# A change to a kernel

A Trainium2 kernel in Tile. Each change is traced through the code before it is run; then its result is given, and at the end why.

## The inputs

From the reference program:

~~~python
D_MODEL = 1024
BATCH = 1
SEQ = 512
DEPTH = 2
N_MEM = 256
HEAD_DIM = 64
ROPE_DIM = HEAD_DIM // 4
ROPE_THETA = 500000.0
RMS_EPS = 1e-6
N_TOK_HEADS = 12
N_MEM_HEADS = 4
MIX_WIDTH = (N_TOK_HEADS + N_MEM_HEADS) * HEAD_DIM
MEM_Q = N_MEM_HEADS * HEAD_DIM
D_FF = ((8 * D_MODEL // 3 + 255) // 256) * 256
Q_BLOCK = 128
DSA_KV_RANK = 128
DSA_NOPE = HEAD_DIM - ROPE_DIM
IDX_HEADS = 8
IDX_DIM = 64
DSA_TOPK_MAX = 256
DSA_COLS = [N_TOK_HEADS * HEAD_DIM, DSA_KV_RANK, ROPE_DIM,
            IDX_HEADS * IDX_DIM, IDX_DIM, IDX_HEADS, MEM_Q]
NSA_GROUPS = 2
NSA_HPG = N_TOK_HEADS // NSA_GROUPS
CMP_LEN = 32
CMP_STRIDE = 16
CMP_HIDDEN = 128
SLC_LEN = 64
SLC_TOP_MAX = 16
WIN = 512
NSA_Q_BLOCK = 64
FORCE_SCORE = 1e9
NSA_KV = NSA_GROUPS * HEAD_DIM
NSA_COLS = [N_TOK_HEADS * HEAD_DIM, NSA_KV, NSA_KV, NSA_KV, NSA_KV, NSA_KV, NSA_KV,
            N_TOK_HEADS * 3, MEM_Q]
N_A = (DEPTH + 1) // 2
N_B = DEPTH // 2
N_MIXERS = 2
N_GLA_LAYERS = (DEPTH + 1) // 2
def setup_inputs(seed=0):
    out = dict(first_inputs(seed))
    for name, value in second_inputs(seed + 1).items():
        if name != "x":
            out[name + "_2"] = value
    return out
def setup_inputs(seed=0):
    import zlib
    import numpy as np
    out = dict(_drawn_inputs(seed))
    spreads = {}
    factors = {'mem_norm': 8.0,
     'dsa_ckv_norm': 4.453,
     'nsa_cmp_pos_k': 64.0,
     'gla_b_gate_up_2': 8.0,
     'swa_sinks_2': 8.0,
     'ffn_norm': 3.913,
     'nsa_cmp_pos_v': 5.606,
     'nsa_cmp_k_w1': 4.038,
     'nsa_cmp_k_w2': 3.84}
    for name, (base, spread) in spreads.items():
        noise = np.random.default_rng([zlib.crc32(name.encode()), seed]).standard_normal(out[name].shape)
        drawn = base * np.exp(spread * noise) if base else spread * noise
        out[name] = __import__('jax').numpy.asarray(drawn.astype(out[name].dtype))
    for name, factor in factors.items():
        out[name] = (out[name] * factor).astype(out[name].dtype)
    return out
~~~

## The kernel

This version passes the check below. Parts that the changes do not touch are left out, as marked.

~~~python
import functools
from contextlib import ExitStack
import numpy as np
import concourse.bass as bass
import concourse.tile as tile
from concourse import mybir
from concourse._compat import with_exitstack
F32 = mybir.dt.float32
F32R = mybir.dt.float32r
AF = mybir.ActivationFunctionType
ALU = mybir.AluOpType
AX = mybir.AxisListType
P = 128
S = 512
D = 1024
KC = 8
NB = 4
EPS = 1e-6
NEG = -1.0e30
SCALE = 0.125
FF1 = 22
FF2 = 32
C_ID = 0
C_BIAS = 128
C_SWA = 640
C_COS = 896
C_SIN = 960
C_CMPB = 1024
C_CMPM = 1152
C_LCUM = 1280
C_END = 1408
NBLK = 27
NW = 3
ALL = slice(0, S)
HALVES = (slice(0, 256), slice(256, 512))
G_ATTN, G_MEM, G_FFN, G_FIN, G_MIXPRE, G_MIXPOST, G_MLPPRE, G_MLPPOST = 0, 2, 4, 6, 7, 9, 11, 13
G_BOUT = 15
G_BIN = 16
def _consts():
    c = np.zeros((P, C_END), np.float32)
    r = np.arange(P)
    c[:, C_ID:C_ID + P] = np.eye(P, dtype=np.float32)
    c[:, C_BIAS + 384:C_BIAS + 512] = np.where(r[None, :] <= r[:, None], 0.0, NEG)
    c[:, C_SWA:C_SWA + P] = np.where(r[None, :] > r[:, None], 0.0, NEG)
    c[:, C_SWA + P:C_SWA + 2 * P] = np.where(r[None, :] <= r[:, None], 0.0, NEG)
    inv = 500000.0 ** (-np.arange(0, 16, 2, dtype=np.float64) / 16)
    ang = np.arange(S, dtype=np.float64)[:, None] * inv[None, :]
    cos, sin = np.cos(ang).astype(np.float32), np.sin(ang).astype(np.float32)
    cc = np.concatenate([cos, cos], 1).reshape(NB, P, 16).transpose(1, 0, 2)
    ss = np.concatenate([-sin, sin], 1).reshape(NB, P, 16).transpose(1, 0, 2)
    c[:, C_COS:C_COS + 64] = cc.reshape(P, 64)
    c[:, C_SIN:C_SIN + 64] = ss.reshape(P, 64)
    tok = np.arange(S).reshape(NB, P).T
    n = np.arange(32)
    ok = (n * 16 + 31)[None, None, :] <= tok[:, :, None]
    ok = ok & (n < 31)[None, None, :]
    c[:, C_CMPB:C_CMPB + 128] = np.where(ok, 0.0, NEG).reshape(P, 128)
    c[:, C_CMPM:C_CMPM + 128] = ok.astype(np.float32).reshape(P, 128)
    same = (r[:, None] // 64) == (r[None, :] // 64)
    c[:, C_LCUM:C_LCUM + P] = np.where(same & (r[:, None] <= r[None, :]), 1.0 / 16.0, 0.0)
    return c
def run(fs):
    for f in fs:
        f()
def steps(tasks, offsets):
    def step(n):
        for i in reversed(range(len(offsets))):
            if 0 <= n - offsets[i] < len(tasks):
                tasks[n - offsets[i]][i]()
    return [functools.partial(step, n) for n in range(len(tasks) + offsets[-1])]
def mesh(a, b):
    out = []
    weave([functools.partial(out.append, f) for f in a], ([functools.partial(out.append, f) for f in b], 0, 1))
    return out
def weave(main, *fills):
    n, at = len(main), [0] * len(fills)
    for i, f in enumerate(main):
        f()
        for j, (fs, a, b) in enumerate(fills):
            while at[j] < len(fs) and (i + 1 - a * n) * len(fs) >= (at[j] + 1) * (b - a) * n:
                fs[at[j]]()
                at[j] += 1
    for j, (fs, a, b) in enumerate(fills):
        run(fs[at[j]:])
class Core:
    def __init__(self, ctx, tc, a):
        self.tc, self.nc, self.a = tc, tc.nc, a
        self.T, self.V, self.A, self.G = tc.nc.tensor, tc.nc.vector, tc.nc.scalar, tc.nc.gpsimd
        mk = lambda name, bufs, **k: ctx.enter_context(tc.tile_pool(name=name, bufs=bufs, **k))
        self.cp = mk("cp", 1)
        self.bp = mk("bp", NBLK)
        self.wp = mk("wp", 4)
        self.sp = mk("sp", 2)
        self.pp = mk("pp", 4, space=bass.MemoryType.PSUM)
        self.n, self.np, self.nm, self.more, self.evacs, self.wcut = 0, False, 0, None, "AAV", 1024
    def uid(self, s):
        self.n += 1
        return f"{s}_{self.n}"
    def blk(self, shape, dt, name):
        return self.bp.tile(list(shape), dt, tag="blk", name=self.uid(name))
    def pair(self, name):
        return self.blk([P, 2, S], F32R, name)
    def sm(self, shape, tag, bufs, dt=F32):
        return self.sp.tile(list(shape), dt, tag=tag, name=self.uid(tag), bufs=bufs)
    def lt(self, shape, tag, bufs, dt=F32):
        return self.lp.tile(list(shape), dt, tag=tag, name=self.uid(tag), bufs=bufs)
    def t2(self, shape=(P, S), dt=F32):
        return self.sm(shape, "t2", 3, dt)
    def t4(self, shape=(P, S), dt=F32):
        return self.sm(shape, "sm_s", 6, dt)
    def fd(self, shape=(P, S), dt=F32):
        return self.sm(shape, "fd", 2, dt)
    def t1(self, shape=(P, 256), dt=F32):
        return self.sm(shape, "t1", 4, dt)
    def psum(self, tag, dt=F32):
        if tag == "any":
            self.np = not self.np
            tag = "ps" if self.np else "tr"
        if tag == self.more:
            self.nm += 1
            if self.nm % (2 if tag == "acc" else 3) == 0:
                tag = "more"
        return self.pp.tile([P, 512], dt, tag=tag, name=self.uid(tag), bufs=1 if tag in ("acc", "more") else 2)
    def ps(self):
        self.np = not self.np
        return self.psum("ps" if self.np else "tr")
    def gm(self):
        return self.psum("gm")
    def acc(self):
        return self.psum("acc")
    def lo(self, out, src, hi, eng=None):
        (eng or self.V).tensor_tensor(out, src, hi.bitcast(F32), ALU.subtract)
    def split(self, src, hi, lo, eng=None):
        self.A.activation(hi, src, AF.Copy)
        self.lo(lo, src, hi, eng)
    def wraw(self):
        return self.wp.tile([P, 1024], F32, tag="raw", name=self.uid("raw"), bufs=3)
    def wunit(self, src, n=1024, eng=None):
        raw = self.wraw()
        hi, lo = (self.wp.tile([P, 1024], F32R, tag=t, name=self.uid(t), bufs=NW) for t in ("whi", "wlo"))
        self.nc.sync.dma_start(raw[:, :n], src)
        self.A.activation(hi[:, :n], raw[:, :n], AF.Copy)
        w = 256 if eng is self.G else self.wcut
        for a in range(0, n, w):
            s = slice(a, min(a + w, n))
            self.lo(lo[:, s], raw[:, s], hi[:, s], eng)
        return hi, lo
    def mm3(self, out, l, r, start, stop):
        mm = self.T.matmul
        mm(out, l[0], r[0], start=start, stop=False)
        mm(out, l[0], r[1], start=False, stop=False)
        mm(out, l[1], r[0], start=False, stop=stop)
    def sums(self, srcs, sl=ALL, scale=None, eng=None):
        into = self.sm([P, S], "rb", 3), self.sm([P, S], "rb", 3)
        self.sums_in(srcs, sl, into, 0, len(srcs), scale, eng)
        return self.sums_out(sl, into)
    def sums_in(self, srcs, sl, into, c0, n, scale=None, eng=None):
        acc, last = into
        for c, x in enumerate(srcs, c0):
            kw = {} if scale is None else {"scale": scale(c)}
            o = acc if c == 0 else last if c == n - 1 else self.t2()
            self.A.activation(o[:, sl], x, AF.Square, **kw)
            if 0 < c < n - 1:
                (eng or self.G).tensor_tensor(acc[:, sl], acc[:, sl], o[:, sl], ALU.add)
    def sums_out(self, sl, into):
        acc, last = into
        ps = self.gm()
        for b in range(sl.start // P, sl.stop // P):
            t = slice(b * P, (b + 1) * P)
            self.T.matmul(ps[:, b:b + 1], acc[:, t], self.ones[:, 0:1], start=True, stop=False)
            self.T.matmul(ps[:, b:b + 1], last[:, t], self.ones[:, 0:1], start=False, stop=True)
        return ps[:, sl.start // P:sl.stop // P]
    def rsqrt(self, v, n):
        s = self.sm([P, 16], "rs_s", 2)
        y = self.sm([P, 16], "rsq", 6)
        t = self.sm([P, 16], "rs_t", 2)
        self.A.activation(s[:, :n], v, AF.Sqrt)
        self.V.reciprocal(y[:, :n], s[:, :n])
        self.V.tensor_tensor(t[:, :n], v, y[:, :n], ALU.mult)
        self.V.tensor_tensor(t[:, :n], t[:, :n], y[:, :n], ALU.mult)
        self.V.tensor_scalar(t[:, :n], t[:, :n], -0.5, 1.5, ALU.mult, ALU.add)
        self.V.tensor_tensor(y[:, :n], y[:, :n], t[:, :n], ALU.mult)
        return y[:, :n]
    def meanv(self, ssum, n, dim, mul=None):
        v = self.sm([P, 16], "mv", 4)[:, :n]
        if mul is None:
            self.V.tensor_scalar(v, ssum, 1.0 / dim, EPS, ALU.mult, ALU.add)
        else:
            self.V.scalar_tensor_tensor(v, ssum, 1.0 / dim, mul, ALU.mult, ALU.mult)
            self.V.tensor_scalar(v, v, EPS, None, ALU.add)
        return v
    def rms(self, srcs, sl=ALL, dim=D, eng=None):
        n = (sl.stop - sl.start) // P
        return self.rsqrt(self.meanv(self.sums(srcs, sl, eng=eng), n, dim), n)
    def bcast(self, y, nb=NB, out=None):
        n = nb * P
        dg = self.t2()
        self.V.tensor_tensor(dg[:, :n].rearrange("p (b t) -> p b t", t=P),
                             self.ident[:, None, :].to_broadcast([P, nb, P]),
                             y[:, :, None].to_broadcast([P, nb, P]), ALU.mult)
        ps = self.gm()
        self.T.matmul(ps[:, :n], self.ones, dg[:, :n], start=True, stop=True)
        if out is None:
            out = self.sm([P, S], "rb", 3)[:, :n]
        self.A.activation(out, ps[:, :n], AF.Copy)
        return out
    def act_of(self, gain, sl=ALL, into=None):
        out = into or [self.pair("act") for _ in range(KC)]
        run(self.act_steps(gain, sl, out))
        return out
    def act_steps(self, gain, sl, out):
        return [lambda c=c: self.scaled(gain, sl, c, out[c][:, 0, sl], out[c][:, 1, sl]) for c in range(KC)]
    def act_half(self, gain, sl):
        ts = [self.blk([P, 2, 2, 256], F32R, "ah") for _ in range(4)]
        out = [(ts[c // 2][:, c % 2, 0], ts[c // 2][:, c % 2, 1]) for c in range(KC)]
        for c, o in enumerate(out):
            self.scaled(gain, sl, c, *o)
        return out
    def scaled(self, gain, sl, c, hi, lo):
        self.A.activation(hi, self.x[:, c, sl], AF.Copy, scale=gain(c))
        self.V.scalar_tensor_tensor(lo, self.x[:, c, sl], gain(c), hi.bitcast(F32), ALU.mult, ALU.subtract)
    def xs(self, sl=ALL):
        return [self.x[:, c, sl] for c in range(KC)]
    def gain(self, col, c):
        return self.gains[:, col * KC + c:col * KC + c + 1]
    def gainf(self, col):
        return lambda c: self.gain(col, c)
    def part(self, x, sl):
        return (x[0][:, sl], x[1][:, sl]) if isinstance(x, tuple) else (x[:, 0, sl], x[:, 1, sl])
    def gemm_fm(self, act, ws, outs, sl=ALL, order=range(KC)):
        order = list(order)
        for k in order:
            for w, ps in zip(ws, outs):
                l = tuple(x[:, k * P:(k + 1) * P] for x in w)
                self.mm3(ps, l, self.part(act[k], sl), k == order[0], k == order[-1])
    def tm_weights(self, src, width, eng=None):
        out = []
        for k0, nk in ((0, 3), (3, 3), (6, 2)) if width > 256 else ((0, 4), (4, 4)):
            w = self.wunit(src[:, k0 * width:(k0 + nk) * width], nk * width, eng)
            out += [tuple(x[:, j * width:(j + 1) * width] for x in w) for j in range(nk)]
        return out
    def tm_steps(self, act, src, width, evac, tags=("gm",) * 4, eng=None, nb=NB):
        box = {}
        def load():
            box["w"] = self.tm_weights(src, width, eng)
        def block(b):
            o = self.psum(tags[b])
            for k in range(KC):
                t = slice(b * P, (b + 1) * P)
                self.mm3(o[:, :width], self.part(act[k], t), box["w"][k], k == 0, k == KC - 1)
            evac(b, o)
        return [load] + [lambda b=b: block(b) for b in range(nb)]
    def tm_outer(self, act, ws, width):
        ps = [self.ps() for _ in range(NB)]
        for k in range(KC):
            for b, o in enumerate(ps):
                t = slice(b * P, (b + 1) * P)
                self.mm3(o[:, :width], self.part(act[k], t), ws[k], k == 0, k == KC - 1)
        return ps
    def tr4(self, srcs, tag="gm"):
        ps = self.psum(tag, F32R)
        for j, x in enumerate(srcs):
            self.T.transpose(ps[:, j * P:(j + 1) * P], x, self.identr)
        return ps.bitcast(F32)
    def stack_steps(self, jobs, tag="gm", eng=None, hi="A"):
        def task(*job):
            v = {}
            b, dst = job[-2:]
            def s0():
                src = job[0][:] if len(job) == 3 else job[0][job[1]][:, b]
                v["st"] = st = self.t2([P, 4, 2, 64], F32R)
                src4 = src.rearrange("p (h d) -> p h d", d=64)
                if hi == "A":
                    self.A.activation(st[:, :, 0], src4, AF.Copy)
                else:
                    self.V.tensor_copy(st[:, :, 0], src4)
                self.lo(st[:, :, 1], src4, st[:, :, 0], eng)
            def s1():
                v["ps"] = self.tr4([v["st"][:, j].rearrange("p a d -> p (a d)") for j in range(4)], tag)
            def s2():
                i = v["ps"].rearrange("p (h t) -> p h t", h=4)
                t = slice(b * P, (b + 1) * P)
                for e in range(2):
                    self.A.activation(dst[e][:, :, t], i[:, 2 * e:2 * e + 2], AF.Copy)
            return s0, s1, s2
        return steps([task(*j) for j in jobs], (0, 1, 2))
    def k_stack(self, src, out):
        sh, sl = self.t2([P, NB, 2, 64], F32R), self.t2([P, NB, 2, 64], F32R)
        src = src[:, :, None, :].to_broadcast([P, NB, 2, 64])
        self.A.activation(sh, src, AF.Copy)
        self.lo(sl, src, sh)
        for i, st in enumerate((sh, sl)):
            ps = self.tr4([st[:, b].rearrange("p a d -> p (a d)") for b in range(NB)])
            if i:
                self.V.tensor_copy(out[:, i], ps)
            else:
                self.A.activation(out[:, i], ps, AF.Copy)
    def rope(self, x, nh, eng=None, b0=0):
        e, nb = eng or self.G, x.shape[1]
        wide = lambda t, n: t[:, b0:b0 + nb, None, :].to_broadcast([P, nb, nh, n])
        t, u = (self.t1([P, nb, nh, 16]) for _ in range(2))
        e.tensor_tensor(t, x[:, :, :, 0:16], wide(self.cos, 16), ALU.mult)
        e.tensor_tensor(u[:, :, :, 0:8], x[:, :, :, 8:16], wide(self.sin[:, :, 0:8], 8), ALU.mult)
        e.tensor_tensor(u[:, :, :, 8:16], x[:, :, :, 0:8], wide(self.sin[:, :, 8:16], 8), ALU.mult)
        e.tensor_tensor(x[:, :, :, 0:16], t, u, ALU.add)
    def scores(self, q, b, k, n, out, k0=0):
        t = slice(b * P, (b + 1) * P)
        self.T.matmul(out, q[:, t], k[0][:, k0:k0 + n], start=True, stop=False)
        self.T.matmul(out, q[:, t], k[1][:, k0:k0 + n], start=False, stop=True)
    def softmax(self, sc, p, bias, m, z):
        self.V.tensor_tensor_reduce(p, sc, bias, -SCALE, 3.0e38, ALU.add, ALU.min, accum_out=m)
        self.A.activation(p, p, AF.Exp, bias=m, scale=-1.0, accum_out=z)
    def normalize(self, p, r, gate=None, eng="V"):
        if eng == "V":
            if gate is None:
                self.V.tensor_scalar(p, p, r, None, ALU.mult)
            else:
                self.V.tensor_scalar(p, p, r, gate, ALU.mult, ALU.mult)
            return
        if gate is not None:
            self.G.tensor_tensor(r, r, gate, ALU.mult)
        if eng == "A":
            self.A.activation(p, p, AF.Copy, scale=r)
        else:
            self.G.tensor_tensor(p, p, r.to_broadcast([P, p.shape[-1]]), ALU.mult)
    def transposes(self, p, n):
        ps = self.psum("tr")
        for c in range(n // P):
            s = slice(c * P, (c + 1) * P)
            self.T.transpose(ps[:, s], p[:, s], self.ident)
        return ps
    def causal_tasks(self, qk, half, biases, gate, done, last, engs):
        v = {}
        def task(blocks):
            w, nb = {}, len(blocks)
            n = sum(b + 1 for b in blocks) * P
            end = blocks[-1] == 2 * half + 1
            cols = [slice(0, n)] if nb == 1 else [slice(0, P), slice(P, n)]
            def scores():
                w["sc"] = sc = self.psum("ps")
                for b, s in zip(blocks, cols):
                    self.scores(*qk(b), (b + 1) * P, sc[:, s])
            def softmax():
                w["p"] = self.t4()
                w["z"] = self.sm([P, 2], "sm_z", 6)
                m = self.sm([P, 2], "sm_m", 4)
                for i, (b, s) in enumerate(zip(blocks, cols)):
                    self.softmax(w["sc"][:, s], w["p"][:, s], biases[b], m[:, i:i + 1], w["z"][:, i:i + 1])
            def norm():
                r = self.sm([P, 2], "nm_r", 6)
                self.V.reciprocal(r[:, :nb], w["z"][:, :nb])
                for i, (b, s) in enumerate(zip(blocks, cols)):
                    self.normalize(w["p"][:, s], r[:, i:i + 1], None if gate is None else gate(b), engs[b])
            def trans():
                w["ps"] = self.transposes(w["p"], n)
            def evac():
                if half == 0:
                    v["buf"] = o = self.blk([P, 384], F32, "pt")
                    i = w["ps"][:, :n]
                else:
                    if not end:
                        v["buf"] = self.blk([P, 4, 256], F32, "pt")
                    b, = blocks
                    o = v["buf"][:, :b + 1, (b - 2) * P:(b - 1) * P]
                    i = w["ps"][:, :n].rearrange("p (c t) -> p c t", t=P)
                self.pt_copy(o, i)
            def s3():
                if end:
                    done(v["buf"])
            def s4():
                if end and last is not None:
                    last()
            return scores, softmax, norm, trans, evac, s3, s4
        return [task((2, )), task((3, ))] if half else [task((0, 1))]
    OFFS = (0, 1, 2, 4, 5, 6, 7)
    def pt_copy(self, o, i):
        e = self.evacs[self.nev % len(self.evacs)]
        self.nev += 1
        if e == "A":
            self.A.activation(o, i, AF.Copy)
        else:
            self.V.tensor_copy(o, i)
    def pv(self, acc, parts, start, stop):
        n = len(parts)
        for i, (v, p, t0) in enumerate(parts):
            for e in range(2):
                self.T.matmul(acc[e * 64:e * 64 + 64, t0:t0 + p[e].shape[-1]], v[e], p[e],
                              start=start and i == 0, stop=stop and i == n - 1)
    def causal_parts(self, half, vals, ps):
        if half == 0:
            return [((vals(c),) * 2, [p[:, s] for p in ps], c * P) for c, s in enumerate((slice(0, 256), slice(256, 384)))]
        return [((vals(c),) * 2, [p[:, c, t:] for p in ps], t) for c, t in enumerate((0, 0, 0, P))]
    def cat_pair(self, cat, j, pair, sl=ALL):
        self.split(pair, cat[j][:, 0, sl], cat[j][:, 1, sl])
    def mem_steps(self, layer, out):
        first = not hasattr(self, "mr")
        if first:
            self.mr, self.mrb = self.cp.tile([P, 2], F32, name="mr"), self.cp.tile([P, 256], F32, name="mrb")
        act, kts, vts = [], out.setdefault("k", []), out.setdefault("v", [])
        def load(i):
            raw = self.wraw().rearrange("p (c t) -> p c t", c=4)
            hi, lo = (self.blk([P, 4, 256], F32R, "ma") for _ in range(2))
            self.nc.sync.dma_start(raw, self.a["memT"][:, 4 * i:4 * i + 4])
            if first:
                self.sums_in([raw[:, c] for c in range(4)], slice(0, 256), sq, 4 * i, KC)
            for c in range(4):
                g = self.gain(G_MEM + layer, 4 * i + c)
                self.A.activation(hi[:, c], raw[:, c], AF.Copy, scale=g)
                self.V.scalar_tensor_tensor(lo[:, c], raw[:, c], g, hi[:, c].bitcast(F32), ALU.mult, ALU.subtract)
                act.append((hi[:, c], lo[:, c]))
        def stats():
            sl = slice(0, 256)
            r = self.rsqrt(self.meanv(self.sums_out(sl, sq), 2, D), 2)
            self.V.tensor_copy(self.mr, r)
            self.bcast(self.mr, 2, self.mrb)
        sq = first and (self.sm([P, S], "rb", 3), self.sm([P, S], "rb", 3))
        def keys(u):
            w = self.wunit(self.a["w_memk"][layer, u], 1024, self.G)
# ... lines 419 to 446 left out
    def mem_tasks(self, kv, cat, half):
        tasks = []
        for j in range(2):
            accs, buf = {}, {}
            tasks += [self.mem_task(kv, cat, j, half, i, accs, buf) for i in range(2)]
        return tasks
    def mem_task(self, kv, cat, j, half, i, accs, buf):
        w = {}
        b = 2 * half + i
        def s0():
            w["sc"] = sc = self.psum("ps")
            for e in range(2):
                kt = kv["k"][j]
                self.scores(cat[6 + j][:, e], b, (kt[:, 0, e], kt[:, 1, e]), 256, sc[:, e * 256:e * 256 + 256])
        def softmax():
            sc = w["sc"]
            m = self.sm([P, 2], "mm_m", 4)
            w["z"] = z = self.sm([P, 2], "mm_z", 6)
            self.V.tensor_reduce(m, sc.rearrange("p (h k) -> p h k", h=2), AX.X, ALU.max)
            self.V.tensor_scalar(m, m, -SCALE, None, ALU.mult)
            w["p"] = p = self.t4()
            for e in range(2):
                self.A.activation(p[:, e * 256:e * 256 + 256], sc[:, e * 256:e * 256 + 256], AF.Exp,
                                  bias=m[:, e:e + 1], scale=SCALE, accum_out=z[:, e:e + 1])
        def norm():
            r = self.sm([P, 2], "nm_r", 6)
            self.V.reciprocal(r, w["z"])
            for e in range(2):
                self.normalize(w["p"][:, e * 256:e * 256 + 256], r[:, e:e + 1], None, "VG"[e])
        def trans():
            w["ps"] = self.transposes(w["p"], 512)
        def s2():
            if i == 0:
                buf["b"] = self.blk([P, 4, 256], F32, "pt")
            self.pt_copy(buf["b"][:, :, i * P:(i + 1) * P], w["ps"].rearrange("p (c t) -> p c t", t=P))
        def s3():
            if i == 0:
                return
            accs["a"] = acc = self.acc()
            self.pv(acc, [([kv["v"][0][:, c, 2 * j + e] for e in range(2)],
                           [buf["b"][:, 2 * e + c] for e in range(2)], 0) for c in range(2)], True, True)
        def s4():
            if i:
                self.pair_half(accs["a"], cat, 6 + j, half)
        return s0, softmax, norm, trans, s2, s3, s4
    def pair_half(self, acc, cat, j, half):
        self.cat_pair(cat, j, acc[:, 0:256], slice(half * 256, half * 256 + 256))
    def proj(self, cat, w, sl, evac, tag="any", eng=None):
        def step(u):
            wu, ps = self.wunit(w[u], eng=eng), self.psum(tag)[:, sl]
            self.gemm_fm(cat, [wu], [ps], sl)
            evac(u, ps)
        return [functools.partial(step, u) for u in range(KC)]
    def feed(self, nh, chunk, w_down, out):
        groups, hid = _groups(nh), {}
        def up(gi, act, sl=ALL, tag="any", eng=None):
            def step(i, j):
                t = hid.setdefault((gi, i), None) or self.pair("hid")
                hid[gi, i] = t
                chunk(j, t, act, sl, tag, eng)
            return [functools.partial(step, i, j) for i, j in enumerate(groups[gi])]
        def down(gi, sl=ALL):
            gk = len(groups[gi])
            nper = 8 // gk
            def step(u):
                w = self.wunit(w_down[groups[gi][0] + u])
                for i in range(nper):
                    ps = self.ps()[:, sl]
                    for k in range(gk):
                        s = slice((i * gk + k) * P, (i * gk + k + 1) * P)
                        self.mm3(ps, (w[0][:, s], w[1][:, s]), self.part(hid[gi, k], sl), k == 0, k == gk - 1)
                    out(u * nper + i, ps, sl, gi == 0)
            return [functools.partial(step, u) for u in range(KC // nper)]
        return up, down, len(groups) - 1
    def hidden(self, sl):
        return (self.t1(), self.t1()) if sl.stop - sl.start <= 256 else (self.t4(), self.t4())
    def glu(self, layer, cat):
        h0, h1 = HALVES
        gain = self.gainf(G_FFN + layer)
        w_in, w_o, v = self.a["w_ffn"][layer], self.a["w_o"][layer], {}
        def add(n, ps, sl):
            self.V.tensor_tensor(self.x[:, n, sl], ps, self.x[:, n, sl], ALU.add)
        def chunk(j, o, act, sl, tag, eng):
            ws = [self.wunit(w_in[u], eng=eng) for u in (j, FF1 + j)]
# ... lines 531 to 542 left out
            self.split(u, o[:, 0, sl], o[:, 1, sl], eng)
        up, down, last = self.feed(FF1, chunk, self.a["w_down"][layer], lambda n, ps, sl, first: add(n, ps, sl))
        def stats(sl):
            if sl == h0:
                v["rb"] = self.sm([P, S], "rb", 3)
            self.bcast(self.rms(self.xs(sl), sl), 2, v["rb"][:, sl])
        ah = []
        def first():
            ah.extend(self.act_half(gain, h0))
            stats(h0)
        fill = (self.proj(cat, w_o, h0, lambda u, ps: add(u, ps, h0), "gm", self.G) + [first]
                + up(0, ah, h0, "gm", self.G))
        def rest():
            run(self.proj(cat, w_o, h1, lambda u, ps: add(u, ps, h1)))
            act = [self.pair("act") for _ in range(KC)]
            weave(up(1, ah, h0), (self.act_steps(gain, h1, act) + [lambda: stats(h1)], 0, 0.5))
            weave(up(0, act, h1), (self.act_steps(gain, h0, act), 0, 1))
            run(up(1, act, h1))
            run(down(0))
            for gi in range(2, last + 1):
                run(up(gi, act))
                run(down(gi - 1))
            run(down(last))
        return fill, rest
    def post_steps(self, m, gcol, sl, r2=None):
# ... lines 568 to 570 left out
        def stats():
            ssum = self.sums(m(), sl)
            if r2 is None:
                y = self.rsqrt(self.meanv(ssum, nb, D), nb)
            else:
                r4 = self.sm([P, 16], "pn4", 2)[:, :nb]
                self.V.tensor_tensor(r4, r2[:, b], r2[:, b], ALU.mult)
                y = self.rsqrt(self.meanv(ssum, nb, D, r4), nb)
                self.V.tensor_tensor(y, y, r2[:, b], ALU.mult)
            v["rb"] = self.bcast(y, nb)
        def chunk(c):
            t = self.t1()[:, :nb * P]
            (self.G if c % 2 else self.V).tensor_tensor(t, m()[c], v["rb"], ALU.mult)
            self.V.scalar_tensor_tensor(self.x[:, c, sl], t, self.gain(gcol, c), self.x[:, c, sl], ALU.mult, ALU.add)
        return stats, [functools.partial(chunk, c) for c in range(KC)]
    def mixer_out(self, layer, cat, w, evac, nxt, tag="any", eng=None):
# ... lines 587 to 589 left out
        def mix(sl, tag="any", eng=None):
            def ev(u, ps):
                if u == 0:
                    ts = [self.blk([P, 4, 256], F32, "m") for _ in range(2)]
                    m[sl.start] = [ts[c // 4][:, c % 4] for c in range(KC)]
                evac(u, m[sl.start][u], ps)
            return self.proj(cat, w, sl, ev, tag, eng)
        def both(a, b):
            return [f for p in zip(a, b) for f in p]
        def post(sl):
            stats, chunks = self.post_steps(lambda: m[sl.start], G_MIXPOST + layer, sl)
            return [stats] + both(chunks, self.act_steps(gain, sl, v["act"]))
        def chunk(j, o, act, sl, tag, eng):
            w, ps = self.wunit(w_up[j], eng=eng), self.psum(tag)[:, sl]
            self.gemm_fm(v["act"], [w], [ps], sl)
            t, q = self.hidden(sl)
            self.A.activation(t, ps, AF.Relu)
            self.V.tensor_tensor(q, t, t, ALU.mult)
            self.split(q, o[:, 0, sl], o[:, 1, sl], eng)
        def out(n, ps, sl, first):
            f = v["f"]
            if first:
                self.A.activation(f[n][:, sl], ps, AF.Copy)
            else:
                self.V.tensor_tensor(f[n][:, sl], ps, f[n][:, sl], ALU.add)
        up, down, last = self.feed(FF2, chunk, self.a["w_down2"][layer], out)
        v["act"] = [self.pair("act") for _ in range(KC)]
        fill = mix(h0, tag, eng)
        def rest():
# ... lines 619 to 622 left out
            r = self.rms(self.xs())
            r2 = self.sm([P, 16], "mlp_r2", 2)
            self.V.tensor_tensor(r2[:, :NB], r, r, ALU.mult)
            ts = [self.blk([P, 2, S], F32, "f") for _ in range(4)]
# ... lines 627 to 639 left out
    def start(self, first=0):
        nc, a = self.nc, self.a
        c = self.cp.tile([P, C_END], F32, name="consts")
        self.gains = self.cp.tile([P, 18 * KC], F32, name="gains")
        self.x = self.cp.tile([P, KC, S], F32, name="x")
# ... lines 645 to 659 left out
        self.ones = self.cp.tile([P, P], F32, name="ones")
        self.G.memset(self.ones, 1.0)
        self.identr = self.cp.tile([P, P], F32R, name="identr")
        self.smalls = self.cp.tile([P, 128 + 256 + 16 + 112 + 64], F32, name="smalls")
# ... lines 664 to 673 left out
    def evac_to(self, t, n, r, s=0, at=0):
        return lambda b, ps: self.A.activation(t[:, b, at:at + n], ps[:, s:s + n], AF.Copy, scale=r[:, b:b + 1])
    def layer0(self):
# ... lines 677 to 694 left out
        def index_keys():
            self.rope(ms[:, :, None, 0:64], 1, self.V)
            self.V.tensor_scalar(wi, ms[:, :, 64:72], 8.0 ** -0.5 * 64.0 ** -0.5, None, ALU.mult)
            self.k_stack(ms[:, :, 0:64], ki)
        def logits(b, h):
# ... lines 700 to 708 left out
            elif h % 2:
                self.G.tensor_tensor(r[:, :n], r[:, :n], wh.to_broadcast([P, n]), ALU.mult)
                self.G.tensor_tensor(odd[b], odd[b], r[:, :n], ALU.add)
            else:
                self.V.scalar_tensor_tensor(biases[b], r[:, :n], wh, biases[b] if h else self.bias[b],
                                            ALU.mult, ALU.add)
            if h == 7:
                self.V.tensor_tensor(biases[b], biases[b], odd[b], ALU.add)
        def top(b, i):
            s = biases[b]
            m8 = self.lt([P, 8], f"m8{b}", 2)
            self.V.max(m8, s)
            self.V.match_replace(out=s, in_to_replace=m8, in_values=s, imm_value=-3.0e38)
            if i == 15:
                self.V.tensor_scalar(s, s, -2.0e38, NEG, ALU.is_gt, ALU.mult)
# ... lines 724 to 746 left out
        def q_steps(g):
            def first():
                tqs[g] = self.blk([P, NB, 256], F32, "tq")
            evac = lambda b, ps: self.evac_to(tqs[g], 256, rstd)(b, ps)
            return [first] + self.tm_steps(act, w[3 + g], 256, evac, eng=self.G)
        def stacks(g):
            def rope():
                self.rope(tqs[g].rearrange("p b (h d) -> p b h d", d=64), 4, self.V)
            dst = []
            def heads():
                dst.extend(self.pair("qT") for _ in range(2))
                qT[2 * g:2 * g + 2] = dst
            return ([rope] if g < 3 else []) + [heads] + self.stack_steps([(tqs, g, b, dst) for b in range(NB)])
# ... lines 760 to 784 left out
    def dsa_tasks(self, j, qT, kk, vv, biases, half):
        ps, out = [], []
        def products(p):
            ps.append(p)
            if len(ps) == 2:
                self.accs[j, half] = acc = self.acc()
                self.pv(acc, self.causal_parts(half, lambda c: vv[:, c], ps), True, True)
        for e in range(2):
            out += self.causal_tasks(lambda b, e=e: (qT[j][:, e], b, (kk[:, 0], kk[:, 1])), half, biases, None,
                                     products, self.pair_last(qT, j, half) if e else None, "GGGV")
        return out
    def pair_last(self, cat, j, half):
        return lambda: self.pair_half(self.accs.pop((j, half)), cat, j, half)
    def layer1(self):
# ... lines 799 to 816 left out
        def kv_steps(br):
            def evac(b, ps):
                self.evac_to(tk[br], 256, rstd)(b, ps)
                self.evac_to(gf, 18, rstd, 256, br * 18)(b, ps)
            return self.tm_steps(act, self.a["w_nsakv"][br], 274, evac, ("any", "any", "gm", "gm"))
        def gates():
            self.A.activation(gf, gf, AF.Exp, scale=-1.0)
            self.V.tensor_scalar(gf, gf, 1.0, None, ALU.add)
            self.V.reciprocal(gf, gf)
        tqs, qT, cTs = [None] * 4, [None] * KC, [None] * 3
        def q_steps(g):
            def first():
                tqs[g] = self.blk([P, NB, 256], F32, "tq")
            evac = lambda b, ps: self.evac_to(tqs[g], 256, rstd)(b, ps)
            return [first] + self.tm_steps(act, self.a["w_nsa"][g], 256, evac, ("any",) * 4)
        kT, vT = [], []
        def keys(br):
            self.rope(tk[br][:, :, 0:128].rearrange("p b (g d) -> p b g d", d=64), 2)
            kT.append([self.pair("kT") for _ in range(2)])
            vT.append(tk[br][:, :, 128:256].rearrange("p b (g d) -> p b g d", g=2))
            for g in range(2):
                self.k_stack(tk[br][:, :, g * 64:g * 64 + 64], kT[br][g])
        def prep(g):
            dst = []
            def rope():
                self.rope(tqs[g].rearrange("p b (h d) -> p b h d", d=64), 4)
            def heads():
                dst.extend(self.pair("qT") for _ in range(2))
                qT[2 * g:2 * g + 2] = dst
            stack = lambda to: self.stack_steps([(tqs, g, b, to) for b in range(NB)], eng=self.G, hi="V")
            if g == 3:
                return [heads] + stack(dst)
            probs, trans = self.cmp_steps(g, tqs, kcm, gate, cTs)
            return probs + [rope, heads] + stack(dst) + [trans]
# ... lines 851 to 857 left out
        def spread():
            for i in range(4):
                r = slice(i * 32, i * 32 + 32)
                self.V.tensor_copy(vz[r, i], vcm[r])
# ... lines 862 to 872 left out
    def compress(self, kcs, w1, w2, kcm, vcm):
        def step(i):
            kc4 = kcs[:, i].rearrange("p (n c t) -> p t n c", c=8, t=2)
            st = [self.t2([P, 2, 32, 8]) for ab in range(2)]
            for g in range(2):
                for par in range(2):
                    for ab in range(2):
                        pos = self.pos[g * 64:g * 64 + 64, i, par, ab * 8:ab * 8 + 8]
                        (self.G if ab else self.V).tensor_tensor(
                            st[ab][par * 64:par * 64 + 64, g], kc4[g * 64:g * 64 + 64, par],
                            pos[:, None, :].to_broadcast([64, 32, 8]), ALU.add)
            ph = self.ps()
            hv = ph[:, :62].rearrange("p (g n) -> p g n", g=2)
# ... lines 886 to 892 left out
            self.V.tensor_tensor(t, y, y, ALU.mult)
            self.V.tensor_scalar(t, t, 0.044715, 1.0, ALU.mult, ALU.add)
            self.V.tensor_tensor(t, t, y, ALU.mult)
            self.A.activation(t, t, AF.Tanh, scale=0.7978845608028654)
            self.V.tensor_scalar(t, t, 0.5, 0.5, ALU.mult, ALU.add)
            self.V.tensor_tensor(u, t, y, ALU.mult)
            if i == 0:
# ... lines 900 to 914 left out
    def cmp_steps(self, g, tqs, kcm, gate, cTs):
        v = {}
        def queries(i):
            pt = self.gm()
            for b in range(NB):
                self.T.transpose(pt[:, b * P:(b + 1) * P], tqs[g][:, b, i * P:(i + 1) * P], self.ident)
            v[i] = t = self.t2()
            self.A.activation(t, pt, AF.Copy)
        def probs():
# ... lines 924 to 934 left out
            self.A.activation(s, ps.rearrange("p (b h n) -> p b h n", b=NB, h=4), AF.Copy, scale=SCALE)
            self.V.tensor_tensor(s, s, wide(self.cmpb), ALU.add)
            self.V.tensor_reduce(m, s, AX.X, ALU.max)
            self.V.tensor_tensor(s, s, mb, ALU.subtract)
            self.A.activation(s, s, AF.Exp)
            self.G.tensor_tensor(s, s, wide(self.cmpm), ALU.mult)
            self.V.tensor_reduce(m, s, AX.X, ALU.add)
            self.V.tensor_scalar(m, m, 1e-30, None, ALU.max)
            self.V.reciprocal(m, m)
            self.V.tensor_tensor(m, m, gate[:, :, 4 * g:4 * g + 4, 0], ALU.mult)
            self.V.tensor_tensor(s, s, mb, ALU.mult)
        def trans():
            pt = self.gm()
            for b in range(NB):
                self.T.transpose(pt[:, b * P:(b + 1) * P], v["s"][:, b].rearrange("p h n -> p (h n)"), self.ident)
            cTs[g] = cT = self.blk([P, S], F32, "cT")
            self.A.activation(cT, pt, AF.Copy)
# ... lines 952 to 955 left out
        def products(br, ps, p):
            ps.append(p)
            if len(ps) < 2:
                return
            parts = self.causal_parts(half, lambda c: vT[br][:, c, g], ps)
            if br == 0:
                self.accs[j, half] = self.acc()
            else:
                parts.append(([vz[:, (2 * j + e) % 4, g] for e in range(2)], [cTs[j // 2][:, t]] * 2, 0))
            self.pv(self.accs[j, half], parts, br == 0, br == 1)
# ... lines 966 to 974 left out
    def layer2(self):
        self.more = "acc"
        V = self.V
# ... lines 978 to 982 left out
        vv = self.lt([P, 8], "v12", 1)
        V.tensor_scalar(vv[:, 0:4], self.sums(self.xs()), 1.0 / D, EPS, ALU.mult, ALU.add)
        s2 = self.sums(self.xs(), scale=self.gainf(G_FIN), eng=V)
        e1 = self.sm([P, 16], "pn4", 2)[:, :4]
        V.tensor_scalar(e1, vv[:, 0:4], EPS, None, ALU.mult)
        V.scalar_tensor_tensor(vv[:, 4:8], s2, 1.0 / D, e1, ALU.mult, ALU.add)
        r = self.lt([P, 8], "r12", 1)
        V.tensor_copy(r, self.rsqrt(vv, 8))
# ... lines 991 to 996 left out
        def v_evac(h):
            ts = [self.blk([P, 2, 2, 256], F32R, "v") for _ in range(2)]
            def evac(b, ps):
                t, rr = ts[b // 2], r12[:, b:b + 1]
                self.A.activation(t[:, b % 2, 0], ps[:, :256], AF.Copy, scale=rr)
                V.scalar_tensor_tensor(t[:, b % 2, 1], ps[:, :256], rr, t[:, b % 2, 0].bitcast(F32),
                                       ALU.mult, ALU.subtract)
            vp[h] = [(ts[b // 2][:, b % 2, 0], ts[b // 2][:, b % 2, 1]) for b in range(NB)]
            return evac
        def v_steps(h):
            return self.tm_steps(act, self.a["w_gla"][h], 256, v_evac(h), eng=self.G)
# ... lines 1008 to 1024 left out
        def gate(b):
            ps = self.ps()
            self.T.matmul(ps, glT[0:17, b * P:(b + 1) * P], wgate[0:17], start=True, stop=True)
            t = ge[b // 2][:, b % 2]
            self.A.activation(t, ps, AF.Abs)
            box["exp"] = self.A.activation(t, t, AF.Exp, scale=-1.0).ins
            V.tensor_scalar(la[b // 2][:, b % 2], ps, 0.0, None, ALU.min)
        def gate_log(b):
            t, l = ge[b // 2][:, b % 2], la[b // 2][:, b % 2]
            with self.tc.issue_after(box["exp"]):
                self.A.activation(t, t, AF.Ln, bias=self.ones[:, 0:1])
            V.tensor_tensor(l, l, t, ALU.subtract)
        sgs = {}
        def g_steps(h):
            sgs[h] = sg = self.blk([P, NB, 256], F32, "sg")
            def evac(b, ps):
                self.A.activation(sg[:, b], ps[:, :256], AF.Silu, scale=r12[:, b:b + 1])
                self.G.tensor_tensor(sg[:, b], sg[:, b], self.gnorm, ALU.mult)
            return self.tm_steps(act, self.a["w_gla"][4 + h], 256, evac, eng=self.G)
        gates = [functools.partial(f, b) for f in (gate, gate_log) for b in range(NB)]
        weave(gates, (v_steps(1), 0, 1))
        def final(c):
            t = self.t2()
            self.G.tensor_tensor(t, self.x[:, c], rb1, ALU.mult)
            self.A.activation(self.x[:, c], t, AF.Copy, scale=self.gain(G_FIN, c))
# ... lines 1050 to 1059 left out
                def unit(i, h=h):
                    o = self.gm()
                    self.gemm_fm(act, [self.wunit(self.a["w_glaqk"][h + 1 + i], eng=self.G)], [o])
                    ps.append(o)
# ... lines 1064 to 1071 left out
        def nxt(sl):
            self.act = self.act or [self.pair("act") for _ in range(KC)]
            return self.act_steps(self.gainf(G_MIXPRE + 1), sl, self.act)
# ... lines 1075 to 1078 left out
        V, st = self.V, {}
# ... lines 1080 to 1089 left out
        self.A.activation(ki, ps, AF.Exp, scale=-1.0)
# ... lines 1091 to 1095 left out
    def gla_qk(self, st, pq, pk):
        V, e, ki, qd, dec = self.V, st["e"], st["ki"], st["qd"], st["dec"]
        V.scalar_tensor_tensor(qd, pq, 128.0 ** -0.5, e, ALU.mult, ALU.mult)
        V.tensor_tensor(ki, pk, ki, ALU.mult)
        v4 = lambda t: t.rearrange("p (b c t) -> p b c t", b=NB, c=2)
        de = dec[:, :, 0:1].to_broadcast([P, NB, 64])
        V.tensor_tensor(v4(e)[:, :, 0], v4(ki)[:, :, 0], de, ALU.mult)
        self.G.tensor_copy(v4(e)[:, :, 1], v4(ki)[:, :, 1])
    def gla_steps(self, st, vs):
        V, kx, ki, qd, dec, db = self.V, st["e"], st["ki"], st["qd"], st["dec"], st["db"]
# ... lines 1106 to 1111 left out
        def intra():
            pa = self.ps()
            for b in range(NB):
                t0, t1, t2 = b * P, b * P + 64, b * P + P
                self.T.matmul(pa[:, t0:t1], ki[:, t0:t2], qd[:, t0:t1], start=True, stop=True)
                self.T.matmul(pa[:, t1:t2], kx[:, t0:t2], qd[:, t1:t2], start=True, stop=True)
            am = self.t2([P, NB, P])
            self.A.activation(am, pa.rearrange("p (b t) -> p b t", b=NB), AF.Copy)
            self.G.affine_select(am, am, pattern=[[0, NB], [1, P]], compare_op=ALU.is_ge, fill=0.0, base=0,
                                 channel_multiplier=-1)
            self.split(am.rearrange("p b t -> p (b t)"), at[:, 0], at[:, 1])
        def keys():
            kd = self.t2()
            for c in range(2):
                V.tensor_tensor(v4(kd)[:, :, c], v4(kx)[:, :, c], do, ALU.mult)
            pk = self.ps()
            for b in range(NB):
                t = slice(b * P, (b + 1) * P)
                self.T.transpose(pk[:, t], kd[:, t], self.ident)
            self.split(pk, ke[:, 0], ke[:, 1])
        def queries():
            V.tensor_tensor(v4(qd)[:, :, 1], v4(qd)[:, :, 1], de, ALU.mult)
            self.split(qd, qs[:, 0], qs[:, 1])
        def block(b):
# ... lines 1136 to 1142 left out
            if b < NB - 1:
# ... lines 1144 to 1148 left out
                else:
                    V.scalar_tensor_tensor(sn, state[-1][0], db[:, b:b + 1], pd[:, :256], ALU.mult, ALU.add)
                sh = self.fd([P, 2, 256], F32R)
                self.split(sn, sh[:, 0], sh[:, 1])
# ... lines 1153 to 1156 left out
    def gla_out(self, st, sg, tag):
        r = self.rsqrt(self.meanv(st["ss"][:, :4], 4, 256), 4)
        cat = [self.pair("cat") for _ in range(2)]
        pts = [self.psum(tag), self.psum(tag)]
        for b in range(NB):
            o = st["os"][b // 2][:, (b % 2) * 256:(b % 2) * 256 + 256]
            self.V.scalar_tensor_tensor(sg[:, b], o, r[:, b:b + 1], sg[:, b], ALU.mult, ALU.mult)
            for c in range(2):
                self.T.transpose(pts[c][:, b * P:(b + 1) * P], sg[:, b, c * P:(c + 1) * P], self.ident)
        for c in range(2):
            self.split(pts[c], cat[c][:, 0], cat[c][:, 1])
        return cat
    def layer3(self):
# ... lines 1170 to 1177 left out
        def unit(u, sl):
            self.gemm_fm(act, [self.wunit(w[u])], [outs[u][:, sl]], sl)
# ... lines 1180 to 1185 left out
        def queries(j, ps):
            t = self.t2()
            self.V.tensor_tensor(t, ps, rb, ALU.mult)
            qT[j] = self.pair("qT")
            for e in range(2):
                st = qT[j][:, e]
                r, ro = slice(e * 64, e * 64 + 64), slice(64 - e * 64, 128 - e * 64)
                bs = bias(2 + j)[r]
                self.A.activation(st[r], t[r], AF.Identity, bias=bs)
                self.V.scalar_tensor_tensor(st[ro], t[r], bs, st[r].bitcast(F32), ALU.add, ALU.subtract)
        def q_steps(j, eng=self.G):
            box = {}
            def load():
                box["w"] = self.wunit(w[2 + j], eng=eng)
            def unit(ks):
                if ks[0] == 0:
                    box["ps"] = self.gm()
                for k in ks:
                    l = tuple(x[:, k * P:(k + 1) * P] for x in box["w"])
                    self.mm3(box["ps"], l, (act[k][:, 0], act[k][:, 1]), k == 0, k == KC - 1)
            return [load] + [lambda a=a: unit((a, a + 1)) for a in range(0, KC, 2)] + [lambda: queries(j, box["ps"])]
        q4 = q_steps(4, None)
        run(q4[:-1])
        for u in range(2):
            t, f = self.t2(), self.t2()
            self.V.tensor_tensor(t, outs[u], rb, ALU.mult)
            self.V.tensor_scalar(f, t, bias(u), None, ALU.add)
            if u == 0:
                for g in range(2):
# ... lines 1215 to 1238 left out
    def swa_task(self, j, b, qT, kh, vv, bufs, ns):
# ... lines 1240 to 1242 left out
        def scores():
            w["sc"] = sc = self.psum("ps")
            for e in range(2):
                self.scores(qT[j][:, e], b, (kh[g][:, 0], kh[g][:, 1]), n, sc[:, e * 256:e * 256 + n],
                            max(b - 1, 0) * P)
        def softmax():
            sc = w["sc"]
            w["z"] = z = self.sm([P, 2], "mm_z", 6)
            m = self.sm([P, 2], "mm_m", 4)
            w["p"] = p = self.t4()
            for e in range(2):
                h = 2 * j + e
                o = slice(e * 256, e * 256 + n)
                self.V.tensor_tensor_reduce(p[:, o], sc[:, o], self.swa[:, 256 - n:256], -SCALE, ns[:, h:h + 1],
                                            ALU.add, ALU.min, accum_out=m[:, e:e + 1])
                self.A.activation(p[:, o], p[:, o], AF.Exp, bias=m[:, e:e + 1], scale=-1.0, accum_out=z[:, e:e + 1])
            w["sk"] = sk = self.lt([P, 2], "sk", 4)
            self.G.tensor_tensor(sk, self.sinks[:, 2 * j:2 * j + 2], m, ALU.add)
            self.A.activation(sk, sk, AF.Exp)
        def norm():
            self.G.tensor_tensor(w["z"], w["z"], w["sk"], ALU.add)
            r = self.sm([P, 2], "nm_r", 6)
            self.V.reciprocal(r, w["z"])
            for e in range(2):
                self.normalize(w["p"][:, e * 256:e * 256 + n], r[:, e:e + 1], None, "VG"[e])
        def trans():
            w["tr"] = tr = self.psum("tr")
            for e in range(2):
                for c in range(n // P):
                    s = slice(e * 256 + c * P, e * 256 + (c + 1) * P)
                    self.T.transpose(tr[:, s], w["p"][:, s], self.ident)
        def s2():
            if b % 2 == 0:
                bufs[j] = self.blk([P, 2, 4, P], F32, "pt")
            v = w["tr"].rearrange("p (e c t) -> p e c t", e=2, c=2)
            at, src = ((0, v[:, :, 0:1]), (1, v), (0, v), (2, v))[b]
            self.pt_copy(bufs[j][:, :, at:at + src.shape[2]], src)
        def s3():
            if b % 2 == 0:
                return
            moves = ((2, 1, 2, 0), (1, 0, 1, 0), (3, 3, 1, P)) if half else ((0, 0, 2, 0), (1, 2, 1, P))
            self.accs[j, half] = acc = self.acc()
            self.pv(acc, [((vv[:, c, g],) * 2,
                           [bufs[j][:, e, at:at + n].rearrange("p n t -> p (n t)") for e in range(2)], t0)
                          for c, at, n, t0 in moves], True, True)
        def s4():
            if b % 2:
                self.pair_last(qT, j, half)()
        return scores, softmax, norm, trans, s2, s3, s4
    def finish(self, sl=ALL):
        def out(c):
            if c % 2:
                self.nc.sync.dma_start(self.a["out"][:, c - 1:c + 1, sl], self.x[:, c - 1:c + 1, sl])
        return [functools.partial(out, c) for c in range(KC)]
@with_exitstack
def body(ctx, tc, a, layers=(0, 1, 2, 3), ffn=True):
    k = Core(ctx, tc, a)
    k.start(layers[0])
    for i in layers:
        with tc.tile_pool(name=f"lp{i}", bufs=1) as k.lp:
            getattr(k, f"layer{i}")()
    run(k.late)
    if layers[-1] != 3:
        run(k.finish())
def _groups(nh):
    first = nh % 4 or 4
    return [list(range(first))] + [list(range(g, g + 4)) for g in range(first, nh, 4)]
def _fm(w):
    kk, n = w.shape
    return np.ascontiguousarray(w.reshape(kk // P, P, n // P, P).transpose(2, 1, 0, 3)).reshape(n // P, P, kk)
def _tm(w, width):
    n = w.shape[1] // width
    return np.ascontiguousarray(w.reshape(KC, P, n, width).transpose(2, 1, 0, 3)).reshape(n, P, KC * width)
def _down(w):
    out = []
    for js in _groups(w.shape[0] // P):
        g, gk = js[0], len(js)
        nper = 8 // gk
        t = w[g * P:(g + gk) * P].reshape(gk, P, KC // nper, nper, P).transpose(2, 1, 3, 0, 4)
        out.append(np.ascontiguousarray(t).reshape(KC // nper, P, 1024))
    return np.concatenate(out)
def _cols(v):
    return v.reshape(-1, P).T
# ... lines 1326 to 1380 left out
def kernel(**inputs):
# ... lines 1382 to 1386 left out
    for name, v in packed.items():
        v = np.ascontiguousarray(v)
        arrays[f"in_{name}"] = v
        args[name] = nc.dram_tensor(f"in_{name}", v.shape, mybir.dt.from_np(v.dtype), kind="ExternalInput").ap()
    args["out"] = nc.dram_tensor("out_0_dram", (P, KC, S), F32, kind="ExternalOutput").ap()
# ... lines 1392 to 1397 left out
~~~

## The check

Each version is built for the chip and then run in the instruction-level simulator with its race detector on. The run must end, and the outputs must be finite and agree with the reference within bounds. A version can fail by a data race, a semaphore race, a deadlock, NaN or inf, wrong values, a read of memory that it has not written, or a refusal by the build. The simulator fills memory that was never written with NaN and refuses most reads of bytes that still belong to an earlier tile. Tile gives a tile its slot at its first write; tiles of one tag take their slots in the order in which the code first writes them, while other ready work may be reordered; a deadlock over slots is found when the kernel is built.

## Change 1, to the kernel above

~~~diff
--- before.py
+++ after.py
@@ -171,11 +171,9 @@
             self.T.matmul(ps[:, b:b + 1], last[:, t], self.ones[:, 0:1], start=False, stop=True)
         return ps[:, sl.start // P:sl.stop // P]
     def rsqrt(self, v, n):
-        s = self.sm([P, 16], "rs_s", 2)
         y = self.sm([P, 16], "rsq", 6)
         t = self.sm([P, 16], "rs_t", 2)
-        self.A.activation(s[:, :n], v, AF.Sqrt)
-        self.V.reciprocal(y[:, :n], s[:, :n])
+        self.G.tensor_scalar(y[:, :n], v, -0.5, None, ALU.pow)
         self.V.tensor_tensor(t[:, :n], v, y[:, :n], ALU.mult)
         self.V.tensor_tensor(t[:, :n], t[:, :n], y[:, :n], ALU.mult)
         self.V.tensor_scalar(t[:, :n], t[:, :n], -0.5, 1.5, ALU.mult, ALU.add)
~~~

### Trace

1. The diff has one hunk, in `rsqrt`. It drops the tile `s` (tag `rs_s`, 2 buffers of [P, 16] fp32), the ScalarE `Sqrt` activation and the VectorE `reciprocal`. It adds `self.G.tensor_scalar(y[:, :n], v, -0.5, None, ALU.pow)`, a GpSimd instruction that reads `v` and writes `y` (tag `rsq`, 6 buffers). The Newton lines after it are unchanged.

2. Memory of `v`: GpSimd cannot access PSUM, so is `v` ever PSUM? Callers printed:
   - `rms` passes `self.meanv(...)`.
   - `stats` in `mem_steps` passes `self.meanv(self.sums_out(sl, sq), 2, D)`.
   - `post_steps` passes `meanv` in both branches.
   - `gla_out` passes `self.meanv(st["ss"][:, :4], 4, 256)`.
   - `layer2` passes `vv`, from `self.lt([P, 8], "v12", 1)`.

   `meanv` returns `self.sm([P, 16], "mv", 4)[:, :n]`, from pool `sp`, which is SBUF. `sums_out` does return a PSUM slice, but only the VectorE instructions in `meanv` read it. `lt` draws from `self.lp`, opened without a PSUM space. Every printed caller therefore hands over SBUF. Callers in the omitted parts of `layer0`, `layer1` and `layer3` cannot be checked.

3. Written bytes of `v`: with n=4, `meanv` writes columns 0 to 3 and the slice has 4 columns. With n=2 it writes 0 to 1. In `layer2`, `vv[:, 0:4]` is written by the first `tensor_scalar` and `vv[:, 4:8]` by the `scalar_tensor_tensor`, then `rsqrt(vv, 8)` reads 8 columns. `y[:, :8]` fits in 16. No unwritten byte is read.

4. Operand legality: the instruction has one tensor input, an fp32 immediate -0.5, a single op and an fp32 output. `tensor_scalar` is not otherwise issued on GpSimd in the printed code, which uses `tensor_tensor`, `tensor_copy`, `memset` and `affine_select` there. Can GpSimd run it with `pow`? The Trainium skill does not say which ALU ops GpSimd carries; its GPSIMD page describes general DSP cores driven by microcode. The form `tensor_scalar(out, in, scalar, None, op)` matches `self.V.tensor_scalar(v, v, EPS, None, ALU.add)` in `meanv`. The enum name `ALU.pow` is not used elsewhere in the printed lines, so a refusal remains possible without a line that shows it.

5. Value: `pow(v, -0.5)` is 1/sqrt(v), the same quantity `reciprocal(sqrt(v))` gave. The Newton line computes t = v·y, then t = v·y², then `-0.5*t + 1.5`, then y·t. With v=4, y=0.5: t=2, t=1, factor 1.0, result 0.5. An error e in y becomes about 1.5e², so even an approximate `pow` is refined. The sign of the exponent agrees with the refinement.

6. Domain: could v be zero or negative? `meanv` adds EPS=1e-6 to a sum of squares in both branches. In `layer2`, `vv[:, 0:4]` has EPS added, and `vv[:, 4:8]` is s2/D plus `e1 = vv*EPS`, at least 1e-12. The power at 1e-12 is 1e6, finite in fp32. No NaN or inf arises.

7. Ordering: the writer of `v` is VectorE, the new reader is GpSimd, and the next reader of `y` is VectorE. Removed with the old block are the VectorE to ScalarE edge, the ScalarE to VectorE edge and the release of `s`. All tiles come from pools, and the Tile dependency tracker records reads and writes of each access and places the semaphores. The GpSimd warning about different Q7 cores concerns cross-partition reads; here core k reads and writes its own 16 partitions.

8. Slots: `rsq` and `rs_t` keep their counts. The first write of `y` moves from VectorE to GpSimd; the first write of `t` remains on VectorE and waits for `y`. Can a `rsq` slot wait for ever? A seventh `y` needs one of the six earlier ones released, exactly as before, with first writes in the same code order. The new wait is in the GpSimd queue. Ahead of it, the `acc += o` in `sums_in` feeds the sum and precedes it in code order; after it, the odd `chunk(c)` multiplies depend on it. No backward dependence appears. The tag `rs_s` disappears and space shrinks by two small tiles.

9. ScalarE tables: removing `Sqrt` drops a table switch only. `with self.tc.issue_after(box["exp"])` concerns the `Exp` and `Ln` activations and does not refer to `Sqrt`.

10. Weighing: values, domain, memory, slots and ordering close. The riskiest new access is the GpSimd read of `v`, closed by `self.sm([P, 16], "mv", 4)` in `meanv`, which is SBUF. The residual doubt is acceptance of `pow` on GpSimd, with no line showing a refusal. The forecast is that the version passes.

Verdict before the run: it passes the check (chance of passing: 85 in 100).

### Result

The version was refused by the build.

~~~text
AssertionError: tensor_scalar on nc.gpsimd: op0=pow and op1=bypass must each be one of bypass, add, subtract, mult, max, min, is_equal, is_gt, is_ge, is_le, is_lt, the Pool engine's TENSOR_SCALAR op set (neuron-cc: NCC_IXCG966 "Instruction engine check failed (Pool)"; a bit-vector op pair is a Vector-engine-only form there, NCC_IBIR766). not_equal and the bit-vector ops run on nc.vector.tensor_scalar; divide, pow, mod and abs_max on neither engine's tensor_scalar
  line 1301, in body: getattr(k, f"layer{i}")()
  line 679, in layer0: rstd = self.rms(self.xs())
  line 192, in rms: return self.rsqrt(self.meanv(self.sums(srcs, sl, eng=eng), n, dim), n)
  line 176, in rsqrt: self.G.tensor_scalar(y[:, :n], v, -0.5, None, ALU.pow)
~~~

## Trying a fix

The message rejects `op0=pow` with `op1=bypass` in `self.G.tensor_scalar(y[:, :n], v, -0.5, None, ALU.pow)`, the added line of `rsqrt`. Step 4 of the trace named this possible refusal but did not settle it. The first call, in `layer0` through `rms`, already meets it, so no tile value matters. The message also says that pow runs on neither engine's `tensor_scalar`, so writing `self.V` for `self.G` would not help. A repair has to supply the power -0.5 with supported operations, for every caller of `rsqrt`, without bringing back `rs_s`, `Sqrt` or the reciprocal. Since v is positive, the power equals exp(-0.5·ln v). `AF.Ln` and `AF.Exp` both occur elsewhere in the kernel, and both steps can write `y` in place. No other printed line uses `ALU.pow`.

~~~diff
--- before.py
+++ after.py
@@ -174,5 +174,6 @@
         y = self.sm([P, 16], "rsq", 6)
         t = self.sm([P, 16], "rs_t", 2)
-        self.G.tensor_scalar(y[:, :n], v, -0.5, None, ALU.pow)
+        self.A.activation(y[:, :n], v, AF.Ln)
+        self.A.activation(y[:, :n], y[:, :n], AF.Exp, scale=-0.5)
         self.V.tensor_tensor(t[:, :n], v, y[:, :n], ALU.mult)
         self.V.tensor_tensor(t[:, :n], t[:, :n], y[:, :n], ALU.mult)
~~~

The rejected operation disappears, while the direct power without `Sqrt`, `rs_s` or a reciprocal remains. EPS keeps v positive; at 1e-12 the logarithm is about -27.6 and the power 1e6. The Newton line reduces a relative error e to about 1.5e². No slot is added, and Tile orders the in-place read and the VectorE readers. The remaining risk is table accuracy or instruction order around the Exp and Ln in `layer2`; neither points to a failure. Chance of passing: 90 in 100.

The patched version passed the check.

The run confirms that the build accepts `AF.Ln` and `AF.Exp` in place of the power and that the outputs stay within bounds; the patched version was not run on a chip. It cures the fault and adds no ordering beyond the data's own. It gives up the part of the change that put the instruction on GpSimd: two ScalarE activations now make `y`, while `Sqrt`, `rs_s` and the reciprocal stay out. The try says that the direct power remains; it does not, since the power is now made from a logarithm and an exponential.

## Why change 1 failed

The rule that decides the case comes from the message: each engine's `tensor_scalar` accepts its own set of ALU ops, and on GpSimd the operation is checked as the instruction is created, before ordering, slots or values count. Before the change these lines kept to a `Sqrt` activation, a VectorE `reciprocal` and, in the Newton step, `mult` and `add`, all of which the passing kernel shows the build to accept.

On a chip. The build refuses this version, so no program exists and nothing reaches a chip.

The trace in hindsight. Step 4 went wrong. It reached the right question, "Can GpSimd run it with `pow`?", and then took the likeness to `self.V.tensor_scalar(v, v, EPS, None, ALU.add)` as support. That line shows the argument form on VectorE with `add`; it says nothing about `pow` or about GpSimd. The step had noted that `ALU.pow` and a GpSimd `tensor_scalar` are absent from the other printed lines, and step 10 still closed the doubt in favour of a pass because no line showed a refusal. The printed code cannot list the op set; the builder's rule does. What the code did show is that both the op and the engine pairing had no printed precedent.

Step 2 says that only the VectorE instructions in `meanv` read the PSUM slice from `sums_out`; `layer2` also reads it, in `V.tensor_scalar(vv[:, 0:4], self.sums(self.xs()), ...)` and, as `s2`, in the `V.scalar_tensor_tensor` that writes `vv[:, 4:8]`. Both are VectorE instructions that write the SBUF tile `vv`, so the step's conclusion about `v` stands. The 1e-12 bound in step 6 and the Newton example in step 5 hold, and the patched version relies on both the positive `v` and the refinement.

To carry over. When a change moves an instruction to another engine or gives it an ALU op that the passing kernel never uses there, check that op against that engine's op set for that very instruction; `pow` is in neither the Pool nor the Vector set for `tensor_scalar`.
